# Reordering the opening of the first layer: input loads over two DMA queues, the row-normalised x tile, and the x transposes

A Trainium2 kernel in Tile, reviewed for correctness before it was run.

## The reference

~~~python
import math
import jax, jax.numpy as jnp
from jax import lax
import numpy as np
D_MODEL = 1024
BATCH = 1
SEQ = 256
DEPTH = 2
HEAD_DIM = 64
N_HEADS_MOBA = 6
N_HEADS_DIL = 6
N_HEADS_MEM = 4
D_MOBA = N_HEADS_MOBA * HEAD_DIM
D_DIL = N_HEADS_DIL * HEAD_DIM
D_MEM = N_HEADS_MEM * HEAD_DIM
D_MIX = D_MOBA + D_DIL + D_MEM
D_IN = 4 * D_MOBA + 4 * D_DIL + 2 * D_MEM
N_MEM = 256
MOBA_BLOCK = 256
MOBA_TOPK = 3
MOBA_Q_CHUNK = 32
DIL_PATTERNS = ((128, 1), (512, 4), (2048, 16))
ROPE_THETA = 10000.0
EPS = 1e-6
kernel_name = "hybrid_moba_dilated_memxattn"
def rms_norm(x, g):
    xf = x.astype(jnp.float32)
    y = xf * lax.rsqrt(jnp.mean(xf * xf, axis=-1, keepdims=True) + EPS)
    return (y * g.astype(jnp.float32)).astype(x.dtype)
def rope(x):
    T = x.shape[2]
    half = HEAD_DIM // 2
    inv = ROPE_THETA ** (-jnp.arange(half, dtype=jnp.float32) / half)
    ang = jnp.arange(T, dtype=jnp.float32)[:, None] * inv[None, :]
    cos, sin = jnp.cos(ang), jnp.sin(ang)
    x1 = x[..., :half].astype(jnp.float32)
    x2 = x[..., half:].astype(jnp.float32)
    out = jnp.concatenate([x1 * cos - x2 * sin, x2 * cos + x1 * sin], axis=-1)
    return out.astype(x.dtype)
def to_heads(t, n):
    B, T, _ = t.shape
    return t.reshape(B, T, n, HEAD_DIM).transpose(0, 2, 1, 3)
def from_heads(t):
    B, H, T, dh = t.shape
    return t.transpose(0, 2, 1, 3).reshape(B, T, H * dh)
def moba_attention(q, k, v):
    B, H, T, dh = q.shape
    nb = -(-T // MOBA_BLOCK)
    Tp = nb * MOBA_BLOCK
    pad = ((0, 0), (0, 0), (0, Tp - T), (0, 0))
    q, k, v = jnp.pad(q, pad), jnp.pad(k, pad), jnp.pad(v, pad)
    kb = k.reshape(B, H, nb, MOBA_BLOCK, dh)
    vb = v.reshape(B, H, nb, MOBA_BLOCK, dh)
    k_mean = jnp.mean(kb.astype(jnp.float32), axis=3)
    topk = min(MOBA_TOPK, nb - 1)
    n_chunks = Tp // MOBA_Q_CHUNK
    q_chunks = q.reshape(B, H, n_chunks, MOBA_Q_CHUNK, dh).transpose(2, 0, 1, 3, 4)
    b_ix = jnp.arange(B)[:, None, None, None]
    h_ix = jnp.arange(H)[None, :, None, None]
    scale = dh ** -0.5
    def one_chunk(args):
        ci, qc = args
        start = ci * MOBA_Q_CHUNK
        c = start // MOBA_BLOCK
        q_pos = start + jnp.arange(MOBA_Q_CHUNK)
        k_pos = c * MOBA_BLOCK + jnp.arange(MOBA_BLOCK)
        own_k = lax.dynamic_index_in_dim(kb, c, axis=2, keepdims=False)
        own_v = lax.dynamic_index_in_dim(vb, c, axis=2, keepdims=False)
        s_own = jnp.einsum('bhqd,bhkd->bhqk', qc, own_k).astype(jnp.float32) * scale
        s_own = jnp.where(k_pos[None, :] <= q_pos[:, None], s_own, -jnp.inf)
        if topk == 0:
            p = jax.nn.softmax(s_own, axis=-1).astype(vb.dtype)
            return jnp.einsum('bhqk,bhkd->bhqd', p, own_v)
        gate = jnp.einsum('bhqd,bhnd->bhqn', qc.astype(jnp.float32), k_mean)
        gate = jnp.where(jnp.arange(nb) < c, gate, -jnp.inf)
        _, idx = lax.top_k(gate, topk)
        valid = idx < c
        sel_k = kb[b_ix, h_ix, idx]
        sel_v = vb[b_ix, h_ix, idx]
        s_sel = jnp.einsum('bhqd,bhqnkd->bhqnk', qc, sel_k).astype(jnp.float32) * scale
        s_sel = jnp.where(valid[..., None], s_sel, -jnp.inf)
        s_sel = s_sel.reshape(B, H, MOBA_Q_CHUNK, topk * MOBA_BLOCK)
        p = jax.nn.softmax(jnp.concatenate([s_own, s_sel], axis=-1), axis=-1).astype(vb.dtype)
        p_own = p[..., :MOBA_BLOCK]
        p_sel = p[..., MOBA_BLOCK:].reshape(B, H, MOBA_Q_CHUNK, topk, MOBA_BLOCK)
        return (jnp.einsum('bhqk,bhkd->bhqd', p_own, own_v)
                + jnp.einsum('bhqnk,bhqnkd->bhqd', p_sel, sel_v))
    out = lax.map(one_chunk, (jnp.arange(n_chunks, dtype=jnp.int32), q_chunks))
    return out.transpose(1, 2, 0, 3, 4).reshape(B, H, Tp, dh)[:, :, :T]
def dilated_attention(q, k, v):
    B, H, T, dh = q.shape
    scale = dh ** -0.5
    outs, lses = [], []
    for window, dil in DIL_PATTERNS:
        W = window // dil
        n = -(-T // (W * dil))
        L = n * W * dil
        pad = ((0, 0), (0, 0), (0, L - T), (0, 0))
        def split(t):
            return jnp.pad(t, pad).reshape(B, H, n, W, dil, dh).transpose(0, 1, 4, 2, 3, 5)
        qs, ks, vs = split(q), split(k), split(v)
        prev = ((0, 0), (0, 0), (0, 0), (1, 0), (0, 0), (0, 0))
        k_cat = jnp.concatenate([jnp.pad(ks, prev)[:, :, :, :-1], ks], axis=4)
        v_cat = jnp.concatenate([jnp.pad(vs, prev)[:, :, :, :-1], vs], axis=4)
        s = jnp.einsum('bhrnqd,bhrnkd->bhrnqk', qs, k_cat).astype(jnp.float32) * scale
        i = jnp.arange(W)[:, None]
        j = jnp.arange(2 * W)[None, :]
        band = (j >= i) & (j <= i + W)
        first = (jnp.arange(n)[:, None, None] > 0) | (j[None] >= W)
        s = jnp.where(band[None] & first, s, -jnp.inf)
        lse = jax.nn.logsumexp(s, axis=-1)
        p = jnp.exp(s - lse[..., None]).astype(v.dtype)
        o = jnp.einsum('bhrnqk,bhrnkd->bhrnqd', p, v_cat)
        outs.append(o.transpose(0, 1, 3, 4, 2, 5).reshape(B, H, L, dh)[:, :, :T])
        lses.append(lse.transpose(0, 1, 3, 4, 2).reshape(B, H, L)[:, :, :T])
    w = jax.nn.softmax(jnp.stack(lses, axis=0), axis=0)
    o_all = jnp.stack(outs, axis=0).astype(jnp.float32)
    return jnp.einsum('pbht,pbhtd->bhtd', w, o_all).astype(q.dtype)
def memory_attention(q, k, v):
    s = jnp.einsum('bhqd,bhkd->bhqk', q, k).astype(jnp.float32) * (HEAD_DIM ** -0.5)
    p = jax.nn.softmax(s, axis=-1).astype(v.dtype)
    return jnp.einsum('bhqk,bhkd->bhqd', p, v)
def hybrid_layer(x, mem, norm_g, w_in, w_out, mem_norm_g, w_mem_kv, qk_g):
    h = rms_norm(x, norm_g)
    proj = jnp.einsum('btd,de->bte', h, w_in)
    sizes = [D_MOBA] * 4 + [D_DIL] * 4 + [D_MEM] * 2
    cuts = [int(c) for c in np.cumsum(sizes)[:-1]]
    a_q, a_k, a_v, a_g, b_q, b_k, b_v, b_g, m_q, m_g = jnp.split(proj, cuts, axis=-1)
    qa = rope(rms_norm(to_heads(a_q, N_HEADS_MOBA), qk_g[0]))
    ka = rope(rms_norm(to_heads(a_k, N_HEADS_MOBA), qk_g[1]))
    oa = from_heads(moba_attention(qa, ka, to_heads(a_v, N_HEADS_MOBA)))
    qb = rope(rms_norm(to_heads(b_q, N_HEADS_DIL), qk_g[2]))
    kb = rope(rms_norm(to_heads(b_k, N_HEADS_DIL), qk_g[3]))
    ob = from_heads(dilated_attention(qb, kb, to_heads(b_v, N_HEADS_DIL)))
    mkv = jnp.einsum('bmd,de->bme', rms_norm(mem, mem_norm_g), w_mem_kv)
    m_k, m_v = jnp.split(mkv, 2, axis=-1)
    qm = rms_norm(to_heads(m_q, N_HEADS_MEM), qk_g[4])
    km = rms_norm(to_heads(m_k, N_HEADS_MEM), qk_g[5])
    om = from_heads(memory_attention(qm, km, to_heads(m_v, N_HEADS_MEM)))
    y = jnp.concatenate([oa * jax.nn.silu(a_g), ob * jax.nn.silu(b_g), om * jax.nn.silu(m_g)], axis=-1)
    return x + jnp.einsum('bte,ed->btd', y, w_out)
def setup_inputs(seed: int = 0) -> dict:
    key = jax.random.key(seed)
    ks = jax.random.split(key, 10)
    f32 = jnp.float32
    x = jax.random.normal(ks[0], (BATCH, SEQ, D_MODEL), f32)
    mem = jax.random.normal(ks[1], (BATCH, N_MEM, D_MODEL), f32)
    norm_g = 1.0 + 0.02 * jax.random.normal(ks[2], (DEPTH, D_MODEL), f32)
    w_in = jax.random.normal(ks[3], (DEPTH, D_MODEL, D_IN), f32) * D_MODEL ** -0.5
    w_out = jax.random.normal(ks[4], (DEPTH, D_MIX, D_MODEL), f32) * (D_MIX ** -0.5) / math.sqrt(2 * DEPTH)
    mem_norm_g = 1.0 + 0.02 * jax.random.normal(ks[5], (DEPTH, D_MODEL), f32)
    w_mem_kv = jax.random.normal(ks[6], (DEPTH, D_MODEL, 2 * D_MEM), f32) * D_MODEL ** -0.5
    qk_g = 1.0 + 0.02 * jax.random.normal(ks[7], (DEPTH, 6, HEAD_DIM), f32)
    return {"x": x, "mem": mem, "norm_g": norm_g, "w_in": w_in, "w_out": w_out,
            "mem_norm_g": mem_norm_g, "w_mem_kv": w_mem_kv, "qk_g": qk_g}
def reference(x, mem, norm_g, w_in, w_out, mem_norm_g, w_mem_kv, qk_g):
    for layer in range(DEPTH):
        x = hybrid_layer(x, mem, norm_g[layer], w_in[layer], w_out[layer],
                         mem_norm_g[layer], w_mem_kv[layer], qk_g[layer])
    return x
_drawn_inputs = setup_inputs
def setup_inputs(seed=0):
    import zlib
    import numpy as np
    out = dict(_drawn_inputs(seed))
    spreads = {}
    factors = {'mem': 2.819, 'norm_g': 8.0, 'mem_norm_g': 8.0, 'qk_g': 8.0}
    for name, (base, spread) in spreads.items():
        noise = np.random.default_rng([zlib.crc32(name.encode()), seed]).standard_normal(out[name].shape)
        drawn = base * np.exp(spread * noise) if base else spread * noise
        out[name] = __import__('jax').numpy.asarray(drawn.astype(out[name].dtype))
    for name, factor in factors.items():
        out[name] = (out[name] * factor).astype(out[name].dtype)
    return out
~~~

## The kernel before

This version passed the check below.

~~~python
from contextlib import ExitStack
import numpy as np
import concourse.bass as bass
import concourse.tile as tile
from concourse import mybir
from concourse._compat import with_exitstack
from concourse.masks import make_identity
F32 = mybir.dt.float32
F32R = mybir.dt.float32r
AF = mybir.ActivationFunctionType
ALU = mybir.AluOpType
AX = mybir.AxisListType
P = 128
T = 256
NT = T // P
D = 1024
KD = D // P
HD = 64
DEPTH = 2
EPS = 1e-6
RAW_BUFS = 3
SPLIT_BUFS = 5
SLOTS = 4
PR_BUFS = 3
PT_BUFS = 4
O_BUFS = 1
D_NORM, D_MEM, D_QK, D_SOFTMAX, D_PT, D_EVAC = 8, 1, 2.5, 5, 2.5, 4
D_FIRST_MEM, D_NEXT_MEM, D_PAIR, D_HEAD = 1, 3, 2, 1
WARM = 17
NEG = -1e30
THETA = 10000.0
C_CAUSAL, C_DIL, C_COS, C_SIN, C_END = 0, 256, 640, 768, 896
def shape_constants():
    q = np.arange(T)[:, None]
    k = np.arange(T)[None, :]
    causal = np.where(k <= q, 0.0, NEG)
    count = (k <= q) * ((q - k <= 128) * 1 + ((q - k) % 4 == 0) + ((q - k) % 16 == 0))
    dil = np.where(count > 0, np.log(np.maximum(count, 1)), NEG)
    half = HD // 2
    inv = (THETA ** (-np.arange(half) / half)).astype(np.float32)
    ang = (np.arange(T, dtype=np.float32)[:, None] * inv[None, :]).astype(np.float64)
    cos, sin = np.cos(ang), np.sin(ang)
    cos2 = np.concatenate([cos, cos], axis=1)
    sin2 = np.concatenate([-sin, sin], axis=1)
    out = np.zeros((P, C_END), np.float32)
    out[:, C_CAUSAL:C_CAUSAL + 256] = causal[P:]
    out[:, C_DIL:C_DIL + 128] = dil[:P, :P]
    out[:, C_DIL + 128:C_DIL + 384] = dil[P:]
    for t in range(NT):
        out[:, C_COS + t * HD:C_COS + (t + 1) * HD] = cos2[t * P:(t + 1) * P]
        out[:, C_SIN + t * HD:C_SIN + (t + 1) * HD] = sin2[t * P:(t + 1) * P]
    return out
@with_exitstack
def hybrid_kernel(ctx: ExitStack, tc: tile.TileContext, x, mem, mem_t, gains, w_in, w_out, w_mem_kv, qk_g, const, out):
    nc = tc.nc
    cp = ctx.enter_context(tc.tile_pool(name="cp", bufs=1))
    wp = ctx.enter_context(tc.tile_pool(name="wp", bufs=2))
    sp = ctx.enter_context(tc.tile_pool(name="sp", bufs=2))
    acc_p = ctx.enter_context(tc.tile_pool(name="acc", bufs=4, space=bass.MemoryType.PSUM))
    wk_p = ctx.enter_context(tc.tile_pool(name="wk", bufs=3, space=bass.MemoryType.PSUM))
    o_p = ctx.enter_context(tc.tile_pool(name="op", bufs=O_BUFS, space=bass.MemoryType.PSUM))
    def work():
        return wk_p.tile([P, 512], F32, tag="wk", name="wk")
    ident = cp.tile([P, P], F32, name="ident")
    make_identity(nc, ident)
    mhalf = cp.tile([P, 16], F32, name="mhalf")
    nc.vector.memset(mhalf, -0.5)
    nc.scalar.activation(cp.tile([P, 16], F32, name="table"), mhalf, AF.Square)
    pinning = [True]
    def pin(ins):
        return tc.keep_in_program_order(ins) if pinning[0] else ins
    memT = cp.tile([P, KD, T], F32, name="memT")
    mem_sb = cp.tile([P, NT, D], F32, name="mem_sb")
    x_sb = cp.tile([P, NT, D], F32, name="x_sb")
    gT = cp.tile([P, 32], F32, name="gT")
    def load_mem(k0, k1):
        pin(nc.sync.dma_start(memT[:, k0:k1], mem_t[k0 * P:k1 * P, :].rearrange("(k p) t -> p k t", p=P)))
    clock, tasks = [0.0], []
    def pe(ins, us):
        tc.keep_in_program_order(ins)
        clock[0] += us
    def mm(out, a, b, start=True, stop=True, shared=False):
        n = b.shape[-1]
        us = 0.02 if shared else max(0.107, n / 2400) if b.dtype == F32R else max(0.214, n / 600)
        pe(nc.tensor.matmul(out, a, b, start=start, stop=stop), us)
    def transpose(out, a):
        pe(nc.tensor.transpose(out, a, ident), 0.109)
    warm = o_p.tile([P, T], F32, tag="o", name="warm")
    def keep_warm(n):
        for _ in range(n):
            pe(nc.tensor.transpose(warm[:, 0:P], ident, ident), 0)
    keep_warm(WARM)
    def poll():
        for task in list(tasks):
            if task[0] <= clock[0]:
                try:
                    task[0] = next(task[1]) + clock[0]
                except StopIteration:
                    tasks.remove(task)
    def spawn(gen, delay):
        tasks.append([clock[0] + delay, gen])
    def finish(enough):
        while not enough():
            clock[0] = max(clock[0], min(t[0] for t in tasks))
            poll()
    def until(cond):
        while not cond():
            yield 0.3
    def products(groups, first, last, x_moves=False):
        for i, j in ((0, 0), (1, 0), (0, 1)):
            for acc, k, x, w in groups:
                a, b = (w[j], x[i]) if x_moves else (x[i], w[j])
                mm(acc, a, b, start=k == first and i + j == 0, stop=k == last and j == 1)
    def rsqrt(dst, ss, n, scale):
        ms = sp.tile([P, n], F32, tag="ms", name="ms", bufs=4)
        pin(nc.vector.tensor_scalar(ms, ss, scale, EPS, op0=ALU.mult, op1=ALU.add))
        pin(nc.gpsimd.tensor_tensor(dst, ms, mhalf[:, :n], op=ALU.pow))
    def row_scale(src, t, name, junk):
        ss = sp.tile([P, 1], F32, tag="ss", name="ss", bufs=4)
        pin(nc.scalar.activation(junk, src[:, t], AF.Square, accum_out=ss))
        r = sp.tile([P, 1], F32, tag=name, name=name, bufs=2)
        rsqrt(r, ss, 1, 1.0 / D)
        return r
    def xm_tiles():
        return [sp.tile([P, KD, T], F32R, tag=c, name=c, bufs=2) for c in ("xmh", "xml")]
    def transposed(src, k2, spare=False):
        ps = (o_p.tile([P, 2 * T], F32, tag="o", name="o") if spare else work()).rearrange(
            "p (a t q) -> p a t q", a=2, t=NT)
        for a in range(2):
            for t in range(NT):
                transpose(ps[:, a, t], src[:, t, (k2 + a) * P:(k2 + a + 1) * P])
        return ps.rearrange("p a t q -> p a (t q)")
    def split_x(dst, v, g, k2):
        hi, lo = dst
        for a in range(2):
            k = k2 + a
            pin(nc.scalar.activation(hi[:, k], v[:, a], AF.Copy, scale=g[:, k:k + 1]))
        for a in range(2):
            k = k2 + a
            pin(nc.vector.scalar_tensor_tensor(lo[:, k], v[:, a], g[:, k:k + 1], hi[:, k].bitcast(F32),
                                               op0=ALU.mult, op1=ALU.subtract))
    cst = cp.tile([P, C_END], F32, name="cst")
    gB = cp.tile([P, DEPTH, 6, HD], F32, name="gB")
    def load_gains(a, b):
        pin(nc.sync.dma_start(gB[:, :, a:b], bass.AP(tensor=qk_g.tensor, offset=qk_g.offset + a * HD,
                                                     ap=[[0, P], [6 * HD, DEPTH], [HD, b - a], [1, HD]])))
    def prepare_tables(l):
        tab = sp.tile([P, 4, 2, NT, HD], F32, tag="tab", name="tab", bufs=1)
        keep = tc.keep_in_program_order
        for kind in range(4):
            g = gB[:, l, kind]
            if kind % 2 == 0:
                keep(nc.gpsimd.tensor_scalar(g, g, 0.125, None, op0=ALU.mult))
            gs = g.rearrange("p (s d) -> p s d", s=2)[:, ::-1, :]
            for t in range(NT):
                keep(nc.gpsimd.tensor_tensor(tab[:, kind, 0, t], g, cst[:, C_COS + t * HD:C_COS + (t + 1) * HD],
                                             op=ALU.mult))
                keep(nc.gpsimd.tensor_tensor(
                    tab[:, kind, 1, t].rearrange("p (s d) -> p s d", s=2), gs,
                    cst[:, C_SIN + t * HD:C_SIN + (t + 1) * HD].rearrange("p (s d) -> p s d", s=2), op=ALU.mult))
        return tab
    whole = []
    def project(xs, chunk, n):
        accs = [acc_p.tile([P, 512], F32, tag="acc", name="acc")[:, :n] for _ in range(NT)]
        def steps():
            for k0, nk, w in chunk:
                if len(w) == 1:
                    for k in range(nk):
                        for t in range(NT):
                            mm(accs[t], whole[0][:, k0 + k, t * P:(t + 1) * P], w[0][:, k], start=k0 + k == 0, stop=False)
                        yield
                    continue
                for ks in [range(nk)] if pinning[0] and nk < 4 else [[k] for k in range(nk)]:
                    products([(accs[t], k0 + k, [x[:, k0 + k, t * P:(t + 1) * P] for x in xs], [p[:, k] for p in w])
                              for t in range(NT) for k in ks], 0, KD - 1)
                    yield
        return accs, steps()
    def project_t(xs, chunk, n):
        accs = [acc_p.tile([P, 512], F32, tag="acc", name="acc")[:, :T] for _ in range(n // P)]
        def steps():
            for k0, nk, w in chunk:
                for k in range(nk):
                    products([(acc, k0 + k, [x[:, k0 + k] for x in xs], [p[:, k, e * P:(e + 1) * P] for p in w])
                              for e, acc in enumerate(accs)], 0, KD - 1, x_moves=True)
                    yield
        return accs, steps()
    def run(projection):
        accs, steps = projection
        for _ in steps:
            poll()
        return accs
    def heads(v):
        return v.rearrange("p (h d) -> p h d", d=HD)
    def normed(acc, n, dst, tables):
        h = n // HD
        sq = sp.tile([P, n], F32, tag="sq", name="sq", bufs=2)
        pin(nc.scalar.activation(sq, acc, AF.Square))
        ss = sp.tile([P, h], F32, tag="hss", name="hss", bufs=4)
        pin(nc.vector.tensor_reduce(ss, heads(sq), axis=AX.X, op=ALU.add))
        rs = sp.tile([P, h], F32, tag="hrs", name="hrs", bufs=4)
        rsqrt(rs, ss, h, 1.0 / HD)
        t1 = sp.tile([P, n], F32, tag="t1", name="t1", bufs=2)
        pin(nc.vector.tensor_tensor(heads(t1), heads(acc), tables[0][:, None, :].to_broadcast([P, h, HD]),
                                    op=ALU.mult))
        if len(tables) > 1:
            t2 = sq
            half = dict(s=2, d=HD // 2)
            pin(nc.vector.tensor_tensor(t2.rearrange("p (h s d) -> p h s d", **half),
                                        acc.rearrange("p (h s d) -> p h s d", **half)[:, :, ::-1, :],
                                        tables[1].rearrange("p (s d) -> p s d", s=2)[:, None]
                                        .to_broadcast([P, h, 2, HD // 2]), op=ALU.mult))
            pin(nc.vector.tensor_tensor(t1, t1, t2, op=ALU.add))
        pin(nc.vector.tensor_tensor(heads(dst), heads(t1), rs.unsqueeze(2).to_broadcast([P, h, HD]), op=ALU.mult))
    live = dict(pr=0, pT=0, o=0, heads=0, pairs=0, s=0, t=0, v=0)
    def pair_of_heads(qn, kn, pair, masks, v, gate, ready, finished):
        ps = work()
        for t in range(NT):
            transpose(ps[:, t * P:(t + 1) * P], qn[:, t, pair * P:(pair + 1) * P])
            transpose(ps[:, 256 + t * P:256 + (t + 1) * P], kn[:, t, pair * P:(pair + 1) * P])
        qkT = sp.tile([P, 2, T], F32, tag="qkT", name="qkT", bufs=SLOTS)
        nc.scalar.copy(qkT.rearrange("p c t -> p (c t)"), ps)
        me = live["pairs"]
        live["pairs"] += 1
        yield D_QK
        yield from until(lambda: live["s"] == me and live["pr"] + 2 <= PR_BUFS)
        live["s"] += 1
        live["pr"] += 2
        scores = [work() for _ in range(2)]
        spans = [slice(0, 2 * P), slice(2 * P, 4 * P)] if masks is None else [slice(0, P), slice(P, 3 * P)]
        for t in range(NT):
            for j in range(2):
                q, k = (qkT[j * HD:(j + 1) * HD, c] for c in range(2))
                mm(scores[j][:, spans[t]], q[:, t * P:(t + 1) * P], k[:, 0:spans[t].stop - spans[t].start])
        pTs = []
        for j in range(2):
            rest = head(2 * me + j, scores[j], spans, masks, pTs)
            spawn(rest, next(rest))
        yield D_SOFTMAX
        yield from until(lambda: len(pTs) == 2)
        yield D_PT
        yield from until(lambda: live["v"] == me and live["o"] < O_BUFS and max(ready.values()) <= clock[0])
        live["v"] += 1
        live["o"] += 1
        o = o_p.tile([P, T], F32, tag="o", name="o")
        late = slice(0, T) if masks is None else slice(P, T)
        n = 2 * T if masks is None else T + P
        for t, to in ((0, slice(0, T)), (1, late)):
            for j in range(2):
                h = 2 * pair + j
                mm(o[j * HD:(j + 1) * HD, to], v[:, t, h * HD:(h + 1) * HD], pTs[j][:, t * T:n if t else T],
                   start=t == 0, stop=t == 1, shared=j)
        live["pT"] -= 2
        yield 0.6
        y = sp.tile([P, T], F32, tag="y", name="y", bufs=2)
        nc.vector.scalar_tensor_tensor(y, o, 0.5, gate[:, pair], op0=ALU.mult, op1=ALU.mult)
        live["o"] -= 1
        finished(y)
    def head(me, s, spans, masks, pTs):
        pr = sp.tile([P, 512], F32, tag="pr", name="pr", bufs=PR_BUFS)
        nm = sp.tile([P, NT], F32, tag="nm", name="nm", bufs=4)
        sums = sp.tile([P, NT], F32, tag="sums", name="sums", bufs=4)
        if masks is None:
            nc.vector.tensor_reduce(nm, s.rearrange("p (t k) -> p t k", t=NT), axis=AX.X, op=ALU.max, negate=True)
            for t in range(NT):
                nc.scalar.activation(pr[:, spans[t]], s[:, spans[t]], AF.Exp, bias=nm[:, t:t + 1],
                                     accum_out=sums[:, t:t + 1])
            blocks = [0, 2 * P, P, 3 * P]
        else:
            for t in range(NT):
                nc.vector.tensor_tensor_reduce(out=pr[:, spans[t]], in0=s[:, spans[t]], in1=masks[t], scale=-1.0,
                                               scalar=3e38, op0=ALU.add, op1=ALU.min, accum_out=nm[:, t:t + 1])
                nc.scalar.activation(pr[:, spans[t]], pr[:, spans[t]], AF.Exp, scale=-1.0, bias=nm[:, t:t + 1],
                                     accum_out=sums[:, t:t + 1])
            blocks = [0, P, 2 * P]
        rinv = sp.tile([P, NT], F32, tag="rinv", name="rinv", bufs=4)
        nc.vector.reciprocal(rinv, sums)
        for t in range(NT):
            nc.scalar.activation(pr[:, spans[t]], pr[:, spans[t]], AF.Copy, scale=rinv[:, t:t + 1])
        yield D_SOFTMAX + D_HEAD * (me % 2)
        yield from until(lambda: live["t"] == me and live["pT"] < PT_BUFS)
        live["t"] += 1
        live["pT"] += 1
        n = P * len(blocks)
        ps = work()
        for i, c in enumerate(blocks):
            transpose(ps[:, i * P:(i + 1) * P], pr[:, c:c + P])
        live["pr"] -= 1
        pT = sp.tile([P, 512], F32, tag="pT", name="pT", bufs=PT_BUFS)
        nc.scalar.copy(pT[:, :n], ps[:, :n])
        pTs.append(pT)
    in_cols = {}
    for i, name in enumerate(["aq", "ak", "av", "ag", "bq", "bk", "bv", "bg"]):
        in_cols[name] = (i * 384, 384)
    for side in "ab":
        c = in_cols[side + "g"][0]
        in_cols[side + "g0"], in_cols[side + "g1"] = (c, 256), (c + 256, 128)
    in_cols["mq"] = (3072, 256)
    in_cols["mg"] = (3328, 256)
    e_rows = {"om": (6, 2), "ob": (3, 3), "oa": (0, 3)}
    order = []
    for l in range(DEPTH):
        order += [(l, c) for c in ["mkv", "mq", "mg", "bq", "bk", "bv", "bg0", "bg1", "aq", "ak", "av", "ag0", "ag1", "om", "ob", "oa"]]
    units = []
    for i, (l, c) in enumerate(order):
        if c in e_rows:
            e0, n = e_rows[c]
            units += [(i, a, min(2, n - a), D) for a in range(0, n, 2)]
        else:
            n = 512 if c == "mkv" else in_cols[c][1]
            nk = 8 if n <= 256 else 4
            units += [(i, a, nk, n) for a in range(0, KD, nk)]
    splits = []
    for u, (i, a, nk, n) in enumerate(units):
        step = 1024 // n
        splits += [(u, b, step, n) for b in range(a, a + nk, step)]
    raws, parts, loaded = {}, {}, [0]
    def loads():
        while loaded[0] < len(units):
            u = loaded[0]
            loaded[0] += 1
            i, a, nk, n = units[u]
            l, c = order[i]
            if c == "mkv":
                src = w_mem_kv[l]
            elif c in in_cols:
                src = w_in[l][:, in_cols[c][0]:in_cols[c][0] + n]
            else:
                src = w_out[l][e_rows[c][0] * P:, :]
            raws[u] = wp.tile([P, nk, n], F32, tag="raw", name="raw", bufs=RAW_BUFS)
            step = 1 if u == 0 else 2 if u == 1 else nk
            for b in range(0, nk, step):
                e = b + step
                pin(nc.sync.dma_start(raws[u][:, b:e],
                                      src[(a + b) * P:(a + e) * P, :].rearrange("(k p) n -> p k n", p=P)))
                yield
    loading = loads()
    def load(upto):
        while loaded[0] < min(upto, len(units)):
            next(loading, None)
    def split(upto):
        for s in range(len(parts), min(upto, len(splits))):
            u, b, nk, n = splits[s]
            load(u + RAW_BUFS - 1)
            raw = raws[u][:, b - units[u][1]:b - units[u][1] + nk]
            if u == 0:
                parts[s] = (raw,)
                continue
            hi = wp.tile([P, nk, n], F32R, tag="hi", name="hi", bufs=SPLIT_BUFS)
            lo = wp.tile([P, nk, n], F32R, tag="lo", name="lo", bufs=SPLIT_BUFS)
            pin(nc.scalar.copy(hi, raw))
            pin(nc.vector.tensor_tensor(lo, raw, hi.bitcast(F32), op=ALU.subtract))
            parts[s] = (hi, lo)
    at, ahead = [0, 0], [1]
    def weights():
        i = at[0]
        at[0] += 1
        while at[1] < len(splits) and units[splits[at[1]][0]][0] == i:
            s = at[1]
            at[1] += 1
            split(s + ahead[0])
            yield splits[s][1], splits[s][2], parts[s]
    for k in range(KD):
        if k < 2 or k % 2 == 0:
            load_mem(k, k + 1 if k < 2 else k + 2)
        if k == 0:
            pin(nc.sync.dma_start(gT, gains))
        if k < 4 or k % 2 == 0:
            next(loading)
    for t in range(NT):
        pin(nc.sync.dma_start(x_sb[:, t], x[t * P:(t + 1) * P]))
    load(RAW_BUFS + 1)
    pin(nc.sync.dma_start(mem_sb, mem.rearrange("(t p) c -> p t c", p=P)))
    load_gains(4, 6)
    def normed_rows(t, xn):
        r = row_scale(x_sb, t, "r", xn[:, t])
        pin(nc.vector.tensor_scalar(xn[:, t], x_sb[:, t], r, None, op0=ALU.mult))
    def next_mem(dst, g):
        for k2 in range(0, KD, 2):
            pinning[0] = True
            split_x(dst, memT[:, k2:k2 + 2], g, k2)
            pinning[0] = False
            yield D_NEXT_MEM
    for l in range(DEPTH):
        gx = gT[:, 8 * l:8 * l + 8]
        xn = wp.tile([P, NT, D], F32, tag="raw", name="xn", bufs=RAW_BUFS)
        xs = xm_tiles()
        if l == 0:
            mem_xs = xm_tiles()
            whole.append(cp.tile([P, 4, T], F32, name="whole"))
            mkv, steps = project(mem_xs, weights(), 512)
            r_mem = []
            g = gT[:, 16:24]
            for k in range(4):
                pin(nc.vector.tensor_scalar(whole[0][:, k], memT[:, k], g[:, k:k + 1], None, op0=ALU.mult))
                next(steps)
            for k2 in (4, 6):
                split_x(mem_xs, memT[:, k2:k2 + 2], g, k2)
                split(k2 // 2 + 1)
            for t in range(NT):
                normed_rows(t, xn)
            split(SPLIT_BUFS)
            for _ in range(2):
                next(steps)
            for k2 in range(0, KD, 2):
                if k2 == 2:
                    split(SPLIT_BUFS + 1)
                split_x(xs, transposed(xn, k2, k2 == 6), gx, k2)
            mem_gain = gB[:, :, 4]
            pin(nc.gpsimd.tensor_scalar(mem_gain, mem_gain, 0.125, None, op0=ALU.mult))
            ahead[0] = SPLIT_BUFS - 1
        else:
            mkv, steps = project(mem_xs, weights(), 512)
            for t in range(NT):
                normed_rows(t, xn)
            for k in range(KD):
                next(steps)
                if k >= KD // 2:
                    split_x(xs, transposed(xn, 2 * k - KD), gx, 2 * k - KD)
        for _ in steps:
            poll()
        yT = [sp.tile([P, KD, T], F32R, tag=f"yT{i}", name=f"yT{i}", bufs=1) for i in range(2)]
        def gates(accs, dst):
            for e, acc in enumerate(accs):
                th = sp.tile([P, T], F32, tag="th", name="th", bufs=2)
                nc.scalar.activation(th, acc, AF.Tanh, scale=0.5)
                nc.vector.scalar_tensor_tensor(dst[:, e], th, 1.0, acc, op0=ALU.add, op1=ALU.mult)
        def head_tiles(n, nv):
            return [sp.tile([P, NT, n], F32, tag=c, name=c, bufs=1) for c in ("qn", "kn")] + [
                sp.tile([P, NT, nv], F32, tag="v", name="v", bufs=2),
                sp.tile([P, n // P, T], F32, tag="gate", name="gate", bufs=2)]
        done = set()
        def finished(y, e, yT=yT, done=done):
            done.add(e)
            nc.scalar.copy(yT[0][:, e], y)
            nc.vector.tensor_tensor(yT[1][:, e], y, yT[0][:, e].bitcast(F32), op=ALU.subtract)
        def start_heads(pairs, e0, qn, kn, masks, v, gate, ready, delay=D_NORM):
            for pair in range(pairs):
                spawn(pair_of_heads(qn, kn, pair, masks, v, gate, ready,
                                    lambda y, e=e0 + pair: finished(y, e)), delay + D_PAIR * pair)
        qn, kn, kv, gate = head_tiles(256, 512)
        v = kv[:, :, 256:512]
        ready = dict(gate=1e9)
        mq, steps = project(xs, weights(), 256)
        for i, _ in enumerate(steps):
            poll()
            if i == 0:
                for t in range(NT):
                    pin(nc.scalar.activation(kv[:, t], mkv[t], AF.Copy, **(dict(scale=r_mem[t]) if r_mem else {})))
            if i == 3 and l == 0:
                mem_junk = sp.tile([P, D], F32, tag="v", name="mem_junk", bufs=2)
                r_mem.append(row_scale(mem_sb, 0, "rmem", mem_junk))
        for t, acc in enumerate(mq):
            normed(acc, 256, qn[:, t], [gB[:, l, 4]])
        if l == 0:
            r_mem.append(row_scale(mem_sb, 1, "rmem", mem_junk))
            pin(nc.sync.dma_start(cst, const))
            load_gains(0, 4)
        for t in range(NT):
            if l == 0:
                pin(nc.scalar.activation(kv[:, t], kv[:, t], AF.Copy, scale=r_mem[t]))
            normed(kv[:, t, 0:256], 256, kn[:, t], [gB[:, l, 5]])
        pinning[0] = False
        start_heads(2, 6, qn, kn, None, v, gate, ready, D_NORM + D_MEM)
        tab = prepare_tables(l)
        gates(run(project_t(xs, weights(), 256)), gate)
        ready["gate"] = clock[0] + D_EVAC
        for kind, e0 in ((2, 3), (0, 0)):
            if kind == 2:
                masks = [cst[:, C_DIL:C_DIL + 128], cst[:, C_DIL + 128:C_DIL + 384]]
            else:
                masks = [cst[:, C_CAUSAL + 128:C_CAUSAL + 256], cst[:, C_CAUSAL:C_CAUSAL + 256]]
            if l + 1 < DEPTH and kind == 2:
                mem_xs = xm_tiles()
                spawn(next_mem(mem_xs, gT[:, 24 + 8 * l:32 + 8 * l]), D_FIRST_MEM)
            qn, kn, v, gate = head_tiles(384, 384)
            ready = dict(v=1e9, gate=1e9)
            for i, dst in ((0, qn), (1, kn)):
                for t, acc in enumerate(run(project(xs, weights(), 384))):
                    normed(acc, 384, dst[:, t], (tab[:, kind + i, 0, t], tab[:, kind + i, 1, t]))
            start_heads(3, e0, qn, kn, masks, v, gate, ready)
            for t, acc in enumerate(run(project(xs, weights(), 384))):
                nc.scalar.copy(v[:, t], acc)
            ready["v"] = clock[0] + D_EVAC
            gates(run(project_t(xs, weights(), 256)), gate[:, 0:2])
            gates(run(project_t(xs, weights(), 128)), gate[:, 2:3])
            ready["gate"] = clock[0] + D_EVAC
        whole_banks = [(t, c, 512) for t in range(NT) for c in (0, 512)]
        banks = {}
        last = []
        def out_products(e, w, t, c, n):
            half = c // 512
            products([(banks[t, half][:, c % 512:c % 512 + n], e, [y[:, e, t * P:(t + 1) * P] for y in yT],
                       [p[:, 0, c:c + n] for p in w])], 6, 2)
        for c in ("om", "ob", "oa"):
            for k, _, w in weights():
                e = e_rows[c][0] + k
                finish(lambda: e in done)
                if c == "om" and k == 0:
                    banks = {(t, half): acc_p.tile([P, 512], F32, tag="acc", name="acc")
                             for t in range(NT) for half in range(2)}
                if e in (1, 2):
                    last.append((e, w))
                    continue
                for part in whole_banks:
                    out_products(e, w, *part)
                    poll()
        for t, c, n in whole_banks:
            for e, w in last:
                out_products(e, w, t, c, n)
            step = n // 2 if l == DEPTH - 1 and (t, c) == whole_banks[-1][:2] else n
            for a in range(c, c + n, step):
                cols = slice(a, a + step)
                nc.vector.tensor_tensor(x_sb[:, t, cols], banks[t, c // 512][:, a % 512:a % 512 + step],
                                        x_sb[:, t, cols], op=ALU.add)
                if l == DEPTH - 1:
                    nc.sync.dma_start(out[t * P:(t + 1) * P, cols], x_sb[:, t, cols])
def kernel(**inputs):
    import concourse.bacc as _bacc
    from concourse.bass_utils import run_bass_kernel_spmd as _run
    nc = _bacc.Bacc("TRN2", target_bir_lowering=False, num_devices=1)
    arrays, args = {}, []
    def give(name, a):
        a = np.ascontiguousarray(a)
        arrays[f"in_{name}_dram"] = a
        args.append(nc.dram_tensor(f"in_{name}_dram", a.shape, mybir.dt.from_np(a.dtype), kind="ExternalInput").ap())
    for name in ("x", "mem"):
        give(name, np.asarray(inputs[name])[0])
    give("mem_t", np.asarray(inputs["mem"])[0].T)
    give("gains", np.concatenate([np.asarray(inputs[n]).reshape(-1, P) for n in ("norm_g", "mem_norm_g")]).T)
    for name in ("w_in", "w_out", "w_mem_kv", "qk_g"):
        give(name, np.asarray(inputs[name]))
    give("const", shape_constants())
    args.append(nc.dram_tensor("out_0_dram", (T, D), F32, kind="ExternalOutput").ap())
    with tile.TileContext(nc) as tc:
        hybrid_kernel(tc, *args)
    r = _run(nc, [arrays], core_ids=[0])
    return np.asarray(r.results[0]["out_0_dram"]).reshape(1, T, D)
~~~

## The change

The change shortens the start of the kernel. The first two weight units are issued from the ScalarE queue, so that SyncE is free to bring in `mem_t`, the gains and `x` at the same time, and the activation-table warm-up now stands after `load(2)`. The tile for normalised `x` is set aside early, and its two row passes are interleaved with the second half of the memory split. All four transposed pairs of `x` are then put on TensorE between the last two memory projection steps, so that their evacuation overlaps matmul work.

~~~diff
--- before.py
+++ after.py
@@ -64,9 +64,8 @@
     ident = cp.tile([P, P], F32, name="ident")
     make_identity(nc, ident)
     mhalf = cp.tile([P, 16], F32, name="mhalf")
     nc.vector.memset(mhalf, -0.5)
-    nc.scalar.activation(cp.tile([P, 16], F32, name="table"), mhalf, AF.Square)
     pinning = [True]
     def pin(ins):
         return tc.keep_in_program_order(ins) if pinning[0] else ins
     memT = cp.tile([P, KD, T], F32, name="memT")
@@ -329,10 +328,11 @@
             raws[u] = wp.tile([P, nk, n], F32, tag="raw", name="raw", bufs=RAW_BUFS)
             step = 1 if u == 0 else 2 if u == 1 else nk
             for b in range(0, nk, step):
                 e = b + step
-                pin(nc.sync.dma_start(raws[u][:, b:e],
-                                      src[(a + b) * P:(a + e) * P, :].rearrange("(k p) n -> p k n", p=P)))
+                queue = nc.scalar if u < 2 else nc.sync
+                pin(queue.dma_start(raws[u][:, b:e],
+                                    src[(a + b) * P:(a + e) * P, :].rearrange("(k p) n -> p k n", p=P)))
                 yield
     loading = loads()
     def load(upto):
         while loaded[0] < min(upto, len(units)):
@@ -358,17 +358,18 @@
             s = at[1]
             at[1] += 1
             split(s + ahead[0])
             yield splits[s][1], splits[s][2], parts[s]
-    for k in range(KD):
-        if k < 2 or k % 2 == 0:
-            load_mem(k, k + 1 if k < 2 else k + 2)
-        if k == 0:
-            pin(nc.sync.dma_start(gT, gains))
-        if k < 4 or k % 2 == 0:
-            next(loading)
+    load(2)
+    nc.scalar.activation(cp.tile([P, 16], F32, name="table"), mhalf, AF.Square)
+    load_mem(0, 1)
+    pin(nc.sync.dma_start(gT, gains))
+    load_mem(1, 2)
+    load_mem(2, 4)
     for t in range(NT):
         pin(nc.sync.dma_start(x_sb[:, t], x[t * P:(t + 1) * P]))
+        load_mem(4 + 2 * t, 6 + 2 * t)
+    first_xn = wp.tile([P, NT, D], F32, tag="raw", name="xn", bufs=RAW_BUFS)
     load(RAW_BUFS + 1)
     pin(nc.sync.dma_start(mem_sb, mem.rearrange("(t p) c -> p t c", p=P)))
     load_gains(4, 6)
     def normed_rows(t, xn):
@@ -381,9 +382,9 @@
             pinning[0] = False
             yield D_NEXT_MEM
     for l in range(DEPTH):
         gx = gT[:, 8 * l:8 * l + 8]
-        xn = wp.tile([P, NT, D], F32, tag="raw", name="xn", bufs=RAW_BUFS)
+        xn = wp.tile([P, NT, D], F32, tag="raw", name="xn", bufs=RAW_BUFS) if l else first_xn
         xs = xm_tiles()
         if l == 0:
             mem_xs = xm_tiles()
             whole.append(cp.tile([P, 4, T], F32, name="whole"))
@@ -392,20 +393,19 @@
             g = gT[:, 16:24]
             for k in range(4):
                 pin(nc.vector.tensor_scalar(whole[0][:, k], memT[:, k], g[:, k:k + 1], None, op0=ALU.mult))
                 next(steps)
-            for k2 in (4, 6):
+            for t, k2 in enumerate((4, 6)):
+                normed_rows(t, xn)
                 split_x(mem_xs, memT[:, k2:k2 + 2], g, k2)
                 split(k2 // 2 + 1)
-            for t in range(NT):
-                normed_rows(t, xn)
-            split(SPLIT_BUFS)
-            for _ in range(2):
-                next(steps)
-            for k2 in range(0, KD, 2):
-                if k2 == 2:
-                    split(SPLIT_BUFS + 1)
-                split_x(xs, transposed(xn, k2, k2 == 6), gx, k2)
+            next(steps)
+            turned = [transposed(xn, k2, k2 == 6) for k2 in range(0, KD, 2)]
+            next(steps)
+            for k2, v in zip(range(0, KD, 2), turned):
+                split_x(xs, v, gx, k2)
+                if k2 < 4:
+                    split(SPLIT_BUFS + k2 // 2)
             mem_gain = gB[:, :, 4]
             pin(nc.gpsimd.tensor_scalar(mem_gain, mem_gain, 0.125, None, op0=ALU.mult))
             ahead[0] = SPLIT_BUFS - 1
         else:
~~~

## The check

The check is the build for the chip, then a run in the instruction-level simulator with its race detector on. The run must end, and the outputs must be finite and agree with the reference within bounds. The ways it can end:

A. it passes
B. a data race: two accesses to the same memory (SBUF, PSUM or DRAM) that nothing orders, a PSUM bank conflict among them
C. a semaphore race: a wait that different increments can meet, or an increment or clear that is not ordered with a wait and can change what the wait sees
D. deadlock or hang: instructions wait on each other for ever, whether the build finds the cycle, the simulator stops, or the run times out
E. NaN or inf turns up in an output or on the way
F. wrong values: finite, but they differ from the reference by more than the check allows
G. a read of memory that was never written or still holds another tile's data, or an access out of bounds
H. the build refuses the kernel: no space, an operand or instruction that the hardware rules do not allow, or a check of the builder such as low-precision accumulation
I. the chip stops the program with an error

## The review, before the run

**Slots of tag "raw" (least trust).** The tag has `RAW_BUFS = 3` slots, shared by the weight units and `xn`. `units` opens with two mkv units (u=0 and u=1, four k-tiles each), then mq as u=2 and mg as u=3.

`load(2)` issues all four DMAs of u=0 and only the first of the two DMAs of u=1, because it stops once `loaded[0]` reaches 2. `load(RAW_BUFS + 1)` then issues the rest of u=1, all of u=2 and all of u=3. The new `first_xn = wp.tile(...)` stands before that call, but it writes nothing. Tile gives a slot at the first write, so the order of claims is raw0, raw1, raw2, raw3, xn.

- raw0, raw1 and raw2 take the three slots.
- raw3 waits for raw0. raw0 is read directly by the `whole` matmuls, and the four `next(steps)` finish it. raw3 then takes that slot.
- xn therefore needs raw1 or raw2 to be released.

raw1 is released only after splits s=2 and s=3, that is `pin(nc.scalar.copy(hi, raw))` and the VectorE subtract. These are traced by `split(k2 // 2 + 1)`, as split(3) and split(4). raw2 is released only after s=4 and s=5, which come later still.

The old code ran both splits before `normed_rows`. The new loop runs `normed_rows(t, xn)` first, for t=0, ahead of split(3). The first write of xn is `pin(nc.scalar.activation(junk, src[:, t], AF.Square, accum_out=ss))` with `junk = xn[:, 0]`. It is pinned on ScalarE while `pinning[0]` is True, as is the copy of raw1 to `hi`.

So the Square waits for raw1's slot, and raw1's slot waits for a ScalarE copy that must follow the Square. Moving the copy ahead is forbidden by the pin. Giving raw0's slot to xn is forbidden by first-write order, since raw3's DMA comes earlier in the code. This cycle would be found at build. It would be absent if the early `tile()` call reserved a slot, or if only units 0 to 2 were loaded before xn.

**Layer 1.** `load(u + RAW_BUFS - 1)` keeps two raw units ahead and leaves the third slot for xn. That path is unchanged.

**PSUM for `turned`.** Three `work()` tiles fill `wk` (3 bufs) and the fourth uses the single `o` slot. `warm` is finished by then. No evacuation is needed before the fourth transpose, so this is safe. The total remains 4+3+1 = 8 banks.

**mkv steps.** Four steps consume `whole` and raw0. The fifth uses s=2 with `mem_xs` k=4,5, and the sixth uses s=3 with k=6,7. Both are prepared before use.

**hi/lo slots.** Splits s=2..5 need four of `SPLIT_BUFS = 5`. split(5) and split(6) ask only for load(4), which is already done. Safe.

**Loads.** memT is covered by 0–1, 1–2, 2–4, 4–6 and 6–8. Both halves of x and gT are loaded before use. Both queues are HWDGE with plain fp32 copies, and Tile orders each consumer behind its DMA. The second half of raw1 is issued from ScalarE before any compute that needs it.

**Table warm-up.** It still reads `mhalf` after its memset, and its output is never read. Safe.

**Numerics.** The products, split arithmetic and gains are the same; only the order of issue differs. The accumulation flags in `products` are untouched.

**Races.** Tile-generated semaphores cover every new overlap, and there is no hand-written synchronisation.

Chances: A 11%, B 1%, C 1%, D 82%, E 1%, F 1%, G 1%, H 2%, I 0%.

Forecast: D.

## The result

The version deadlocked.

~~~text
DeadlockException: Deadlock detected!
Tile xn_121 (needed by I-149, InstActivation from kernel.py::119) is waiting for a slot of tag 'raw' of pool 'wp' (bufs=3); all of that tag's slots are held by raw_109, raw_123, raw_125.
If the tiles on a line above must be live at the same time, raise bufs= for their tag or give some of them another tag.
  line 534, in kernel: with tile.TileContext(nc) as tc:
~~~

## The repair

A later version passed the same check. Against the failing version:

~~~diff
--- before.py
+++ after.py
@@ -360,6 +360,7 @@
             split(s + ahead[0])
             yield splits[s][1], splits[s][2], parts[s]
     load(2)
+    next(loading)
     nc.scalar.activation(cp.tile([P, 16], F32, name="table"), mhalf, AF.Square)
     load_mem(0, 1)
     pin(nc.sync.dma_start(gT, gains))
@@ -368,7 +369,7 @@
     for t in range(NT):
         pin(nc.sync.dma_start(x_sb[:, t], x[t * P:(t + 1) * P]))
         load_mem(4 + 2 * t, 6 + 2 * t)
-    first_xn = wp.tile([P, NT, D], F32, tag="raw", name="xn", bufs=RAW_BUFS)
+    first_xn = sp.tile([P, NT, D], F32, tag="yT1", name="xn", bufs=1)
     load(RAW_BUFS + 1)
     pin(nc.sync.dma_start(mem_sb, mem.rearrange("(t p) c -> p t c", p=P)))
     load_gains(4, 6)
~~~

## Which parts matter

Each of these was run through the same check:

- only the part of the repair at lines 363 to 363 (from `nc.scalar.activation(cp.tile([P, 16], F32, name="table"), mhalf, AF.Sq`) of the failing version: deadlocked, as before
- only the part of the repair at lines 371 to 371 (from `first_xn = wp.tile([P, NT, D], F32, tag="raw", name="xn", bufs=RAW_BUF`) of the failing version: passed the check

## Why

The fault is that the first write of `xn` moved ahead of the reads that free the slot it needs. Tag `raw` has `RAW_BUFS = 3` slots, and Tile gives a slot at the first write, not at the `tile()` call.

First writes in code order:

1. `load(2)` starts the first weight unit (raw0) and the first half of the second (raw1).
2. `first_xn = wp.tile(...)` follows. It writes nothing, so it takes no slot.
3. `load(RAW_BUFS + 1)` finishes raw1, then starts raw2 (mq) and raw3 (mg).
4. `normed_rows(t, xn)` with t=0 is the first write of `xn`, through `pin(nc.scalar.activation(junk, src[:, t], AF.Square, accum_out=ss))`.

raw0, raw1 and raw2 fill the three slots. The four `next(steps)` that read `whole` finish with raw0, and raw3 takes its slot because its DMA comes earlier in the code than the Square.

The waiter is that Square, in the `k2 = 4` trip. Line 119 of the message counts to the Square in `row_scale`. The holder that could free a slot soonest is raw1. Its last readers are the two splits traced by `split(k2 // 2 + 1)`: split(3) later in the same trip, and split(4) in the next.

Each begins with `pin(nc.scalar.copy(hi, raw))`. That copy is on ScalarE and pinned, so it must follow the Square. The Square waits for raw1's slot, and raw1 waits for copies behind the Square. raw2 and raw3 are split later still.

The tool lists raw_109, raw_123 and raw_125 as holders. Of the weight tiles, only raw0 and raw1 are created before `xn_121`, and raw1 cannot have been released. If the numbers follow creation order, raw_109 is raw1 and the other two are raw2 and raw3. The printed text does not spell out that mapping.

The earlier version ran both splits before `normed_rows`, so raw1's release did not wait on the Square.

The line that repairs it is `first_xn = sp.tile([P, NT, D], F32, tag="yT1", name="xn", bufs=1)`. Run alone, it passed. `xn` no longer competes with the weight units, so the Square can start without raw1.

The new slot is empty at that point. `yT[1]` of layer 0 is first written in `finished`, well after the transposes have read `xn`. Both tiles need 8 KiB per partition (2 × 1024 × 4 bytes and 8 × 256 × 4 bytes), so the tag does not grow. This removes the cycle rather than hiding it.

The added `next(loading)` has nothing to do with the fault: alone it deadlocked as before. It only issues the second half of raw1 ahead of the table activation.

Not run: `bufs=4` for the tag with the loads unchanged, which the tool's hint suggests (raising `RAW_BUFS` itself would also make `load(RAW_BUFS + 1)` claim one more slot before `xn`), and putting both splits back before `normed_rows` while keeping the rest of the change. The evidence does not settle what the extra `next(loading)` gains in time.

## On a chip

The build stops here, so no program reaches a chip. If the same order and slot waits were written by hand, it should hang there too: the Trainium skill's page "TensorE: Matmul & The Clock Gate" gives ScalarE a strict FIFO queue, so the copies behind the waiting Square could never run. No run on a chip is shown.

## The review in hindsight

The review was right and named the same cycle. The deciding step was to order the claims by first write instead of by `tile()` call: "so the order of claims is raw0, raw1, raw2, raw3, xn". That made the early `first_xn` line worthless as a reservation.

It then traced what would release each holder, found that raw1 needed split(3) and split(4), and saw that "The new loop runs `normed_rows(t, xn)` first". Noting that both the Square and the `hi` copy are pinned on ScalarE closed the cycle, since no reordering could rescue it.

The three holders it implied (raw1, raw2, raw3) fit the three the tool lists. Its statement that the cycle would be absent if only units 0 to 2 were loaded before `xn` is reasonable but was not run.

## What to carry to other kernels

When tiles of different purposes share a tag, list their first writes in code order and, for each tile that finds the slots full, name the instructions that release a holder. If every holder has such an instruction pinned behind the waiting write on the same engine, the build will deadlock. Moving a `tile()` call earlier reserves nothing; check the first write instead, above all when a change moves work ahead of the reads that used to free its slot. A tag whose own tile is not written until later may be able to lend its slot, as the repair did with `yT1`; check that the borrower's last reads do not wait on that later write.
